# A change to a kernel

A Trainium2 kernel in raw Bass. Each change is traced through the code before it is run; then its result is given, and at the end why.

## The inputs

From the reference program:

~~~python
D_MODEL = 2048
BATCH = 1
SEQ = 512
DEPTH = 2
N_MIXERS = 2
N_A_LAYERS = (DEPTH + 1) // 2
N_B_LAYERS = DEPTH // 2
EPS = 1e-6
EXPAND = 2
CHUNK = 128
A_WIDTH = EXPAND * D_MODEL
A_GROUPS = 16
A_GROUP_DIM = A_WIDTH // A_GROUPS
B_HEAD_DIM = 128
B_HEADS = D_MODEL // B_HEAD_DIM
B_WIDTH = B_HEADS * B_HEAD_DIM
Q_BLOCK = 128
FORGET_BIAS_MEAN = 3.0
kernel_name = "hybrid_gmlp_fox_interleaved"
_drawn_inputs = setup_inputs
def setup_inputs(seed: int = 0) -> dict:
    key = jax.random.key(seed)
    ks = jax.random.split(key, 13)
    f32 = jnp.float32
    x = jax.random.normal(ks[0], (BATCH, SEQ, D_MODEL), f32)
    a_norm_g = 1.0 + 0.05 * jax.random.normal(ks[1], (N_A_LAYERS, D_MODEL), f32)
    a_w_in = jax.random.normal(ks[2], (N_A_LAYERS, D_MODEL, 3 * A_WIDTH), f32) * D_MODEL ** -0.5
    a_v_norm_g = 1.0 + 0.05 * jax.random.normal(ks[3], (N_A_LAYERS, A_WIDTH), f32)
    a_w_s = jax.random.normal(ks[4], (N_A_LAYERS, A_GROUPS, CHUNK, CHUNK), f32) * CHUNK ** -0.5
    a_b_s = 1.0 + 0.1 * jax.random.normal(ks[5], (N_A_LAYERS, A_GROUPS, CHUNK), f32)
    a_w_out = jax.random.normal(ks[6], (N_A_LAYERS, A_WIDTH, D_MODEL), f32) * A_WIDTH ** -0.5
    b_norm_g = 1.0 + 0.05 * jax.random.normal(ks[7], (N_B_LAYERS, D_MODEL), f32)
    b_w_in = jax.random.normal(ks[8], (N_B_LAYERS, D_MODEL, 4 * B_WIDTH + B_HEADS), f32) * D_MODEL ** -0.5
    b_f_bias = FORGET_BIAS_MEAN + 0.5 * jax.random.normal(ks[9], (N_B_LAYERS, B_HEADS), f32)
    b_q_norm_g = 1.0 + 0.05 * jax.random.normal(ks[10], (N_B_LAYERS, B_HEAD_DIM), f32)
    b_k_norm_g = 1.0 + 0.05 * jax.random.normal(ks[11], (N_B_LAYERS, B_HEAD_DIM), f32)
    b_w_out = jax.random.normal(ks[12], (N_B_LAYERS, B_WIDTH, D_MODEL), f32) * B_WIDTH ** -0.5
    return {"x": x, "a_norm_g": a_norm_g, "a_w_in": a_w_in, "a_v_norm_g": a_v_norm_g,
            "a_w_s": a_w_s, "a_b_s": a_b_s, "a_w_out": a_w_out,
            "b_norm_g": b_norm_g, "b_w_in": b_w_in, "b_f_bias": b_f_bias,
            "b_q_norm_g": b_q_norm_g, "b_k_norm_g": b_k_norm_g, "b_w_out": b_w_out}
def setup_inputs(seed=0):
    import zlib
    import numpy as np
    out = dict(_drawn_inputs(seed))
    spreads = {}
    factors = {'a_v_norm_g': 4.413, 'b_norm_g': 3.763, 'b_q_norm_g': 7.548, 'b_k_norm_g': 8.0}
    for name, (base, spread) in spreads.items():
        noise = np.random.default_rng([zlib.crc32(name.encode()), seed]).standard_normal(out[name].shape)
        drawn = base * np.exp(spread * noise) if base else spread * noise
        out[name] = __import__('jax').numpy.asarray(drawn.astype(out[name].dtype))
    for name, factor in factors.items():
        out[name] = (out[name] * factor).astype(out[name].dtype)
    return out
~~~

## The kernel

This version passes the check below. Parts that the changes do not touch are left out, as marked.

~~~python
from contextlib import ExitStack
import concourse.bass as bass
from concourse import mybir
F32 = mybir.dt.float32
F32R = mybir.dt.float32r
BF16 = mybir.dt.bfloat16
ACT = mybir.ActivationFunctionType
ALU = mybir.AluOpType
AX = mybir.AxisListType
ds = bass.ds
P = 128
EPS = 1e-6
def build_trunk(nc, x, a_norm_g, a_w_in, a_v_norm_g, a_w_s, a_b_s, a_w_out,
                b_norm_g, b_w_in, b_f_bias, b_q_norm_g, b_k_norm_g, b_w_out, out):
    SEQ, D = x.shape[1], x.shape[2]
    NT = SEQ // P
    KC = D // P
    AW = a_w_out.shape[1]
# ... lines 19 to 22 left out
    FB = 512
    HF = SEQ // 2
    NF = D // FB
    KP = KC // 2
    KY = AW // P
    VU = AW // (2 * FB)
    ZU = AW // FB
    NU = VU + ZU
# ... lines 31 to 35 left out
    STEPS = NU * 2 * KP
    B0 = NF * KY
    UB = NU
    KIND = ["qk", "vz", "qk", "vz", "qk", "vz", "vz", "qk"]
    HALVES = [(1, 2), (0, 1), (0, 1), (1, 0), (2, 0), (2, 3), (3, 2), (3, 3)]
    assert all(sorted(h[s] for h, n in zip(HALVES, KIND) if n == kind) == [0, 1, 2, 3]
               for kind in ("qk", "vz") for s in range(2)) and HALVES[-1] == (3, 3)
    NB_U = len(KIND)
    NUT = UB + NB_U
    HG = 4
# ... lines 46 to 48 left out
    K_ORDER = [list(range(KY))] * (NF - 1) + [K_LAST]
    assert sorted(K_LAST) == list(range(KY))
    x_t = x[0].rearrange("(t p) d -> p t d", p=P)
    out_t = out[0].rearrange("(t p) d -> p t d", p=P)
    a_v = a_w_in[0][:, AW:2 * AW].rearrange("r (u s c) -> r u s c", u=VU, s=2)
# ... lines 54 to 61 left out
    yT_dram = nc.dram_tensor("yT_rows", [KY - 4, P, SEQ], F32).ap()
# ... lines 63 to 66 left out
    with ExitStack() as ctx:
        base = (nc.sbuf_base + 31) // 32 * 32
        def at(name, offset, shape, dt=F32):
            return nc.alloc_sbuf_tensor_at(name, shape, dt, offset=base + offset)
        def sem(name):
            return ctx.enter_context(nc.semaphore(name))
        x1h = at("x1h", 0, [P, KP, 4 * HF], F32R)
        x1l = at("x1l", 32768, [P, KP, 4 * HF], F32R)
        x2h = at("x2h", 65536, [P, KP, 3 * HF], F32R)
        x2l = at("x2l", 90112, [P, KP, 3 * HF], F32R)
        z2 = at("z2", 90112, [P, KP, 3, HF])
        junk_x = at("junk_x", 188416, [P, NT, 2 * P])
        raw = at("raw", 114688, [P, 4, 4, FB])
        u_hi = at("u_hi", 147456, [P, 2, 4, FB], F32R)
        u_lo = at("u_lo", 163840, [P, 2, 4, FB], F32R)
        e1 = at("e1", 180224, [P, 2, FB])
        e57 = at("e57", 184320, [P, 2, FB])
# ... lines 84 to 89 stand in the diff
        junk_v = at("junk_v", 200704, [P, FB])
        ws_raw = at("ws_raw", 202752, [P, 4, P])
        t2 = at("t2", 204800, [P, 2, FB])
        yhl = at("yhl", 0, [P, KY - 4, 2, SEQ], F32R)
        ytail = at("ytail", 180224, [P, 4, 2, SEQ], F32R)
# ... lines 95 to 167 left out
        ps = [ctx.enter_context(nc.psum_tensor(f"ps{i}", [P, 4, 512], F32)) for i in range(2)]
        pP, pX, pY, pR = ps[0][:, 0:2, :], ps[0][:, 2:4, :], ps[1][:, 0:2, :], ps[1][:, 2:4, :]
# ... lines 170 to 178 left out
        step_done = sem("step_done")
# ... lines 180 to 200 left out
        s_ready = sem("s_ready")
        s2_ready = sem("s2_ready")
        s4_ready = sem("s4_ready")
        a22_ready = sem("a22_ready")
        x1h_ready = sem("x1h_ready")
        x1_ready = sem("x1_ready")
# ... lines 207 to 245 left out
        tile_used = sem("tile_used")
# ... lines 247 to 303 left out
        def first(u):
            return u == 0 or u == UB
        def halves_before(u):
            return u - 1 if u <= UB else u - 2
        def width_of(u, ph):
            return 4 if first(u) == (ph == 1) else 3
        def raw_of(g):
            return raw[:, g % 4, :, :] if g < STEPS else raw[:, 1 + (g - STEPS) % 3, :, :]
        def raw_wait(g):
# ... lines 313 to 318 stand in the diff
            own = u >= UB and KIND[u - UB] == "vz"
            return [(e1v if own else e1, c11_ready, 0, 1), (cA, c21_ready, 2, 1),
                    (eU, c12_ready, 0, 0), (e57v if own else e57, c22_ready, 2, 0)]
        buffers = products_of(0)
        def turns_before(u):
            return 4 * sum(KIND[b] == "vz" and KIND[b - 1] == "qk" for b in range(1, u - UB))
        def stores_before(u):
            return 4 * sum(KIND[b - 1] == "vz" for b in range(1, u - UB))
        def bank_of(h):
            if h % 2 or h == 0:
                pair, n = pR, (h + 1) // 2
            else:
                pair, n = pY, h // 2 - 1
# ... lines 332 to 344 left out
        def _(sp):
            def load_x(n):
# ... lines 347 to 351 left out
                sp.dma_start(stage[:, n % 3, :, :], x_t[:, :, c * 2 * P:(c + 1) * 2 * P]).then_inc(x_loaded[n % 3], 16)
            def weights(u, row):
                if u < VU:
                    return a_v[row:row + P, u, :, :]
                if u < NU:
                    return a_uz[row:row + P, :, (u - VU) * FB:(u - VU + 1) * FB]
                g0, g1 = HALVES[u - UB]
                c = (0 if KIND[u - UB] == "qk" else 2 * D) + g0 * FB
# ... lines 360 to 386 left out
            def load_y(k):
                if k < 2:
                    sp.wait_ge(t2_stored[k], VU * KP * 8 + ZU * KP * 8)
# ... lines 390 to 404 left out
            def load2(i):
                p, f, k = i // (2 * NF), i // 2 % NF, i % 2
                row = (2 * p + k) * HD
                if i >= R:
                    sp.wait_ge(lo_ready, B0 + i - R + 1)
# ... lines 410 to 450 left out
            for u in range(UB, NUT):
                for ph in range(2):
                    for k in range(KP):
                        if step_of(u, ph, k) >= STEPS + 3:
                            load_step(u, ph, k)
                        if u == NUT - 1 and ph == 1 and k >= 6:
                            for e in range(2):
                                f = 2 * (k - 6) + e
                                sp.wait_ge(step_done, step_of(u, 1, 3 * (k - 6) + 3))
# ... lines 460 to 470 left out
        def _(pool):
# ... lines 472 to 512 left out
            pool.wait_ge(ws_T_ready, VU)
            pool.dma_start(wsT_dram[:, 4 * VU - 4:4 * VU, :], ws_raw[:, :, :]).then_inc(ws_stored, 16)
            pool.wait_ge(ws_stored, VU * 16)
            pool.wait_ge(v_stored, VU * 8 * 16)
# ... lines 517 to 549 left out
            def store_products(u):
# ... lines 551 to 554 left out
                for i, ((buf, _, t0, _), t, ready, count) in enumerate(pieces):
                    pool.wait_ge(ready, n + count)
                    if u + 2 < NUT:
                        pool.wait_ge(step_done, step_of(u + 1, 0, 0) + i + 2)
                    else:
                        pool.wait_ge(step_done, step_of(u + 1, 0, min(i + 2, KP - 1)))
# ... lines 561 to 597 left out
            pool.wait_ge(step_done, step_of(NUT - 1, 1, 0))
# ... lines 599 to 617 left out
        def _(act):
# ... lines 619 to 622 left out
            act.activation(first_use[:, :], mhalf[:, 0:1], ACT.Copy)
            def high(u, ph, k):
                g, n = step_of(u, ph, k), width_of(u, ph)
                act.wait_ge(t_ready, g + 1)
                if g == STEPS:
                    act.wait_ge(step_done, STEPS)
                elif g == STEPS + 1:
                    act.wait_ge(tile_used, B0)
                elif g >= 2:
                    act.wait_ge(step_done, g - 1)
                if ph == 0 and k == 0 and not first(u):
                    act.activation(u_hi[:, u_of(g), 0:2, :], raw_of(g)[:, 0:2, :], ACT.Copy).then_inc(hi1_half, 1)
                    act.activation(u_hi[:, u_of(g), 2:4, :], raw_of(g)[:, 2:4, :], ACT.Copy).then_inc(hi1_ready, 1)
                else:
                    act.activation(u_hi[:, u_of(g), 0:n, :], raw_of(g)[:, 0:n, :], ACT.Copy).then_inc(hi1_ready, 1)
            def store_t2(u, k):
                q = u * KP + k
                act.wait_ge(t2_ready, q + 1)
# ... lines 641 to 663 stand in the diff
                    .then_inc(x1h_ready, 1)
# ... lines 665 to 672 stand in the diff
            def x_square(i):
# ... lines 674 to 683 stand in the diff
                                   accum_out=ssx8[:, t, c:c + 1]).then_inc(sq_ready, 1)
# ... lines 685 to 702 stand in the diff
                act.wait_ge(m7_done, u + 1)
                act.activation(p57[:, :, :], pX, ACT.Copy).then_inc(e7_ready, 1)
            def end_leave(u):
                act.wait_ge(m6_done, u + 1)
                if u == 0:
# ... lines 708 to 712 left out
                act.activation(eU[:, :, :], pP, ACT.Copy).then_inc(eU_ready, 1)
# ... lines 714 to 727 left out
            def z_gate(j, h):
                z, z_done, t0, _ = buffers[h]
                m, m_done, _, _ = buffers[2 + h]
                if h == 0:
                    if j == 0:
                        act.wait_ge(v_gained, 4 * VU)
                        act.wait_ge(ws_stored, VU * 16)
# ... lines 735 to 737 left out
                act.wait_ge(z_done, VU + j + 1)
                for t in range(2):
                    ins = act.activation(y0[:, t0 + t, :], z[:, t, :], ACT.Tanh, scale=hrstd_a[:, t0 + t:t0 + t + 1])
                ins.then_inc(tanh_ready, 1)
                act.wait_ge(m_done, VU + j + 1)
                for t in range(2):
                    ins = act.activation(m[:, t, :], m[:, t, :], ACT.Gelu_apprx_tanh,
                                         scale=rstd_a[:, t0 + t:t0 + t + 1])
                ins.then_inc(gelu_ready, 1)
            def v_scale(j, e):
# ... lines 748 to 752 left out
                for c in range(NT):
                    ins = act.activation(m[:, c, :], m[:, c, :], ACT.Copy, scale=vrstd[:, c:c + 1])
                ins.then_inc(v_scaled, 1)
            def y_leave(j, e):
                act.wait_ge(yA_psum, 2 * j + e + 1)
                act.activation((cA[:, :, :], y0[:, 0:2, :])[e], pR, ACT.Copy).then_inc(yA_out, 1)
            def y_high(k):
                act.wait_ge(y_loaded[k % 2], (k // 2 + 1) * 16)
                if k == 0:
                    act.wait_ge(step_done, STEPS - KP)
                elif k == KC:
                    act.wait_ge(step_done, STEPS)
                act.activation(yhl[:, k, 0, :], t2[:, k % 2, :], ACT.Copy).then_inc(yAh_ready, 1)
# ... lines 766 to 775 stand in the diff
                    high(0, 0, k + 1)
                else:
                    x_high2(0)
                    high(0, 1, 0)
                store_t2(0, k)
                if k + 1 < KP:
                    x_high1(k + 1)
                if k >= 6:
# ... lines 784 to 794 stand in the diff
                for ph in range(2):
                    for k in range(KP):
                        high(u, ph, k)
                        if ph == 0:
                            store_t2(u, k)
                            if k == 0:
                                end_leave(u - 1)
                                if u > VU + 1:
                                    y_leave(u - VU - 2, 1)
                            elif u <= VU:
                                if k <= 4:
                                    v_gate(u - 1, k - 1)
                            elif k == 2 or k == 3:
                                z_gate(u - VU - 1, k - 2)
                        else:
                            if k == 0:
                                middle_leave(u)
                            if u <= VU:
                                if k == 5:
                                    act.wait_ge(ws_psum, u)
                                    act.activation(ws_raw[:, :, :], pR[:, 0, :].rearrange("p (g t) -> p g t", g=4),
                                                   ACT.Copy).then_inc(ws_T_ready, 1)
                            elif k == 1 or k == 2:
                                v_scale(u - VU - 1, k - 1)
                            elif k == 7:
                                y_leave(u - VU - 1, 0)
                            if u == NU - 1 and k >= 1:
                                y_high(k - 1)
            def split(i):
                act.wait_ge(w_loaded[i % R], i // R * 16 + 16)
                if i >= R:
                    act.wait_ge(tile_used, i - R + 1)
                act.activation(w_hi[:, i % R, :], w_raw[:, i % R, :], ACT.Copy).then_inc(hi_ready, 1)
            def x_square_b(f, t):
# ... lines 829 to 833 left out
                if n == 0:
                    act.wait_ge(tile_used, B0 - KY + 4)
# ... lines 836 to 839 left out
            act.wait_ge(step_done, STEPS - 1)
            for i in range(LEAD):
                split(i)
            end_leave(NU - 1)
# ... lines 844 to 888 left out
            def qk_square(n, u, i):
                buf, done, t0, _ = products_of(u)[i]
# ... lines 891 to 903 left out
                for t in range(2):
                    ins = act.activation(stg[:, c % 2, t, :], buf[:, t, :], ACT.Square,
                                         scale=rstd[:, t0 + t, :])
                ins.then_inc(qk_squares, 1)
            def qk_turned(h):
# ... lines 909 to 916 left out
                act.activation(stg[:, h % 2, 1, :], pR[:, 1, :], ACT.Copy, scale=gk_col).then_inc(qkT_out, 1)
            def v_scale_b(u, i):
                buf, done, t0, _ = products_of(u)[2 + i]
                act.wait_ge(done, u + 1)
                for t in range(2):
                    ins = act.activation(buf[:, t, :], buf[:, t, :], ACT.Copy, scale=rstd[:, t0 + t, :])
                ins.then_inc(v_b, 1)
            def z_tanh(u, i):
                buf, done, t0, _ = products_of(u)[i]
# ... lines 926 to 933 left out
                for t in range(2):
                    ins = act.activation(stg[:, i, t, :], buf[:, t, :], ACT.Tanh, scale=hrstd[:, t0 + t:t0 + t + 1])
                ins.then_inc(tanh_b, 1)
            def wf_high():
                act.wait_ge(consts_loaded, 112)
                act.activation(wf_hi[:, :], wf_raw[:, :], ACT.Copy).then_inc(wf_hi_ready, 1)
# ... lines 940 to 963 left out
            def probs_turned(h):
                one, two = bank_of(h)
                act.wait_ge(probsT_psum, h + 1)
                for b, bank in enumerate((one, two)):
                    ins = act.activation(probs_T[:, side_of(h), b * 4 * P:(b + 1) * 4 * P], bank, ACT.Copy)
                ins.then_inc(probsT_ready, 1)
            def last_turned(h):
                one, _ = bank_of(h)
# ... lines 972 to 974 left out
            def y_high_b(h):
                one, _ = bank_of(h)
# ... lines 977 to 979 left out
                act.activation(y_of(h)[:, 0, :], one, ACT.Copy).then_inc(yh_ready, 1)
# ... lines 981 to 1019 left out
            def split2(i):
                act.wait_ge(w_loaded[i % R], (B0 + i) // R * 16 + 16)
                if i >= R:
                    act.wait_ge(tile2_used, i - R + 1)
                act.activation(w2_hi[:, i % R, :], w2_raw[:, i % R, :], ACT.Copy).then_inc(hi_ready, 1)
            def own_turned(r):
# ... lines 1026 to 1028 left out
                act.activation(qkT_of(h)[:, 1, :], pX[:, 1, :], ACT.Copy, scale=gk_col).then_inc(qkT_out, 1)
# ... lines 1030 to 1069 left out
        def _(pe):
            def product(dst, hi, lo, g, pos, first, last, more=False):
                s = u_of(g)
                for t in range(2):
                    a, b = hi[:, t * P:(t + 1) * P], lo[:, t * P:(t + 1) * P]
                    pe.matmul(dst[:, t, :], a, u_hi[:, s, pos, :], start=first, stop=False, skip_group_check=more)
                    pe.matmul(dst[:, t, :], a, u_lo[:, s, pos, :], start=False, stop=False, skip_group_check=more)
                    mm = pe.matmul(dst[:, t, :], b, u_hi[:, s, pos, :], start=False, stop=last, skip_group_check=more)
                return mm
            def x1(k, s):
                return x1h[:, k, s * HF:(s + 1) * HF], x1l[:, k, s * HF:(s + 1) * HF]
            def x2(k, s):
                return x2h[:, k, s * HF:(s + 1) * HF], x2l[:, k, s * HF:(s + 1) * HF]
            def wait_pR(u):
                if u <= VU + 1 and u > 1:
                    pe.wait_ge(ws_T_ready, u - 1)
                elif VU + 1 < u < NU:
                    pe.wait_ge(yA_out, (u - VU - 1) * 2)
# ... lines 1088 to 1093 left out
            def first_half(u, k):
                g, one, end = step_of(u, 0, k), k == 0, k == KP - 1
                pe.wait_ge(lo1_ready, g + 1)
                if u == 0:
                    pe.wait_ge(x1_ready, k + 1)
                elif u == UB:
# ... lines 1100 to 1106 stand in the diff
                    pe.wait_ge(z_ready, 2 * KP - 2)
                elif one and u > 0:
                    pe.wait_ge(c21_ready, u)
                mm = product(pX, *x1(k, 0), g, 0, one, end)
                if end:
# ... lines 1112 to 1132 stand in the diff
                pe.wait_ge(lo1_ready, g + 1)
                if u == 0:
                    pe.wait_ge(x2_ready, k + 1)
                elif u == UB:
                    pe.wait_ge(x2_ready, KP + k + 1)
                if one:
                    pe.wait_ge(e1_ready, u + 1)
                mm = product(pP, *x2(k, 0), g, 2, False, end, True)
                if end:
# ... lines 1142 to 1144 left out
                mm = product(pX, *x2(k, 2), g, 1, False, end, True)
                if end:
                    mm.then_inc(m4_done, 1)
                if one:
                    pe.wait_ge(e57_ready, u + 1)
                mm = product(pY, *x2(k, 1), g, 0, False, end, True)
                if first(u):
                    if end:
# ... lines 1153 to 1166 stand in the diff
                pe.wait_ge(ws_masked, u)
                pe.wait_ge(c11_ready, u + 1)
                for g in range(4):
                    mm = pe.transpose(pR[:, 0, g * P:(g + 1) * P], ws_raw[:, g, :], ident[:, :])
                mm.then_inc(ws_psum, 1)
            def mix(j, e):
                if e == 0:
                    pe.wait_ge(c11_ready, VU + j + 2 if j < ZU - 1 else NU)
# ... lines 1175 to 1182 left out
            def turn_y(j, e, free):
# ... lines 1184 to 1186 left out
                for f in range(2):
                    for t in range(NT):
                        c = e * GD + f * P
                        mm = pe.transpose(pR[:, f, t * P:(t + 1) * P], y0[:, t, c:c + P], ident[:, :])
# ... lines 1191 to 1203 left out
            for u in range(1, NU):
                for k in range(KP):
                    first_half(u, k)
                for k in range(KP):
                    second_half(u, k)
                    if u <= VU:
                        if k == 3:
                            turn_ws(u)
                    elif k == 1 or k == 3:
                        mix(u - VU - 1, k // 2)
# ... lines 1214 to 1216 left out
            def tile(i, S, hi, lo, start, stop):
# ... lines 1218 to 1224 left out
                mm.then_inc(tile_used, 1)
            def turn_x(k):
# ... lines 1227 to 1232 left out
                dst = pX if c < KP - 2 else pR
                for e in range(2):
                    for t in range(NT):
                        o = (2 * c % 4 + e) * P
                        mm = pe.transpose(dst[:, e, t * P:(t + 1) * P], acc[c // 2][:, t, o:o + P], ident[:, :])
                mm.then_inc(x_turned, 1)
            for f in range(NF):
                if f == 0:
                    pe.wait_ge(eU_ready, NU)
                    pe.wait_ge(c21_ready, NU)
                elif f == 1:
                    pe.wait_ge(c12_ready, NU)
# ... lines 1245 to 1247 left out
                for i, k in enumerate(K_ORDER[f]):
                    if f == 0:
                        if k < KY - 4:
                            pe.wait_ge(yAl_ready, k + 1)
                        else:
                            pe.wait_ge(tail_l, (k - KY + 4) // 2 + 1)
                    y = yhl[:, k, :, :] if k < KY - 4 else ytail[:, k - KY + 4, :, :]
                    tile(f * KY + i, f % 2, y[:, 0, :], y[:, 1, :], i == 0, i == KY - 1)
# ... lines 1256 to 1264 left out
            def turn_head(h, u, dst):
                (k1, *_), (k2, *_), (q1, *_), (q2, *_) = products_of(u)
                c = h % HG * HD
                for s, halves in enumerate(((q1, q2), (k1, k2))):
                    for t in range(NT):
                        mm = pe.transpose(dst[:, s, t * P:(t + 1) * P], halves[t // 2][:, t % 2, c:c + HD],
                                          ident[:, :])
                mm.then_inc(qkT_psum, 1)
            def forget_rstd(u):
                pe.wait_ge(c11_ready, u + 1)
                pe.wait_ge(rstd_ready, 1)
                for t in range(NT):
                    mm = pe.transpose(pR[0:H, 1, t * P:(t + 1) * P], rstd[:, t, :].broadcast_to([P, H]),
                                      ident[:, :])
                mm.then_inc(rstdT_psum, 1)
            def forget(ks):
                pe.wait_ge(wf_hi_ready, 2)
                pe.wait_ge(wf_lo_ready, 2)
                for k in ks:
                    c = 2 * k
# ... lines 1285 to 1291 stand in the diff
                        pe.matmul(o, w[0], a[0], start=(k == 0 and n == 0), stop=False, skip_group_check=True)
                        pe.matmul(o, w[0], a[1], start=False, stop=False, skip_group_check=True)
                        mm = pe.matmul(o, w[1], a[0], start=False, stop=(k == KP - 1 and n == 4),
                                       skip_group_check=True)
                if ks[-1] == KP - 1:
# ... lines 1297 to 1302 left out
            def score(h):
                one, two = bank_of(h)
# ... lines 1305 to 1318 left out
                score_row(h, 2, two, 0)
                score_row(h, 0, two, 3 * P).then_inc(scores, 1)
            def score_last(h):
                one, _ = bank_of(h)
                pe.wait_ge(logits, 3 * h + 1)
                score_row(h, 1, one, 0).then_inc(last_scores, 1)
            def turn_probs(h):
                one, two = bank_of(h)
                pe.wait_ge(probs_ready, 3 * h + 3)
                pe.wait_ge(last_logits, h + 1)
                for b in range(8):
                    mm = pe.transpose((one, two)[b // 4][:, b % 4 * P:(b % 4 + 1) * P],
                                      probs[:, side_of(h), b * P:(b + 1) * P], ident[:, :])
                mm.then_inc(probsT_psum, 1)
            def turn_last(h):
                one, _ = bank_of(h)
# ... lines 1335 to 1340 left out
            def attend(h):
                _, two = bank_of(h)
# ... lines 1343 to 1353 left out
            def turn_yb(h):
                one, _ = bank_of(h)
# ... lines 1356 to 1403 left out
            def half_block(p, f, th):
# ... lines 1405 to 1413 left out
                dst = (pP, pX)[th]
                for k in range(2):
                    n = (p * NF + f) * 2 + k
                    pe.wait_ge(lo_ready, B0 + n + 1)
# ... lines 1418 to 1464 left out
        def _(dve):
# ... lines 1466 to 1480 left out
            def low_halves(u):
                g = step_of(u, 0, 0)
                for i, (done, count) in enumerate(((hi1_half, halves_before(u) + 1), (hi1_ready, g + 1))):
                    r = slice(2 * i, 2 * i + 2)
                    dve.wait_ge(done, count)
                    ins = dve.tensor_tensor(u_lo[:, u_of(g), r, :], raw_of(g)[:, r, :],
                                            u_hi[:, u_of(g), r, :].bitcast(F32), ALU.subtract)
                ins.then_inc(lo1_ready, 1)
            def low(u, ph, k):
                g, n = step_of(u, ph, k), width_of(u, ph)
                dve.wait_ge(hi1_ready, g + 1)
                dve.tensor_tensor(u_lo[:, u_of(g), 0:n, :], raw_of(g)[:, 0:n, :],
                                  u_hi[:, u_of(g), 0:n, :].bitcast(F32), ALU.subtract).then_inc(lo1_ready, 1)
# ... lines 1494 to 1506 stand in the diff
                    dve.wait_ge(tile_used, B0 - KY + 12 + 2 * min(c, KP - 3))
# ... lines 1508 to 1513 stand in the diff
                dve.tensor_tensor(x2l[:, c, :].rearrange("p (s t) -> p s t", s=3), z2[:, c, :, :],
                                  x2h[:, c, :].rearrange("p (s t) -> p s t", s=3).bitcast(F32), ALU.subtract)\
                    .then_inc(x2_ready, 1)
            def x_stats_a():
                dve.wait_ge(sq_ready, KP * NT)
                dve.tensor_reduce(msx_a[:, 0, :], ssx8[:, :, :], AX.X, ALU.add).then_inc(means_ready, 1)
                dve.wait_ge(means_ready, 1)
                dve.tensor_scalar(msx_a[:, 1, :], msx_a[:, 0, :], 1.0 / D, EPS, ALU.mult, ALU.add)\
                    .then_inc(means_ready, 1)
                dve.wait_ge(rstda_ready, 1)
                dve.tensor_scalar(hrstd_a[:, :], rstd_a[:, :], 0.5, None, ALU.mult).then_inc(hrstda_ready, 1)
            def sum_57(u):
                e = products_of(u)[3][0]
                dve.wait_ge(e7_ready, u + 1)
                if first(u):
                    dve.wait_ge(step_done, step_of(u, 1, 0))
                else:
                    dve.wait_ge(m5_done, u if u < UB else u - 1)
                dve.tensor_tensor(e[:, :, :], e[:, :, :], pY, ALU.add).then_inc(e57_ready, 1)
            def sum_11(u):
                e = products_of(u)[0][0]
                dve.wait_ge(e1_ready, u + 1)
                dve.wait_ge(step_done, step_of(u + 1, 0, 0) if first(u) else step_of(u, 1, 0))
                dve.tensor_tensor(e[:, :, :], e[:, :, :], pR, ALU.add).then_inc(c11_ready, 1)
            def sums_end(u):
# ... lines 1539 to 1542 left out
                elif u <= VU:
                    dve.wait_ge(v_stored, u * 128)
                elif u < NU:
                    dve.wait_ge(yA_stored[0], (u - VU) * 16)
# ... lines 1547 to 1549 left out
                dve.scalar_tensor_tensor(e[:, :, :], e[:, :, :], -1.0, eU[:, :, :], ALU.mult, ALU.subtract)\
                    .then_inc(c22_ready, 1)
                if first(u):
                    dve.wait_ge(m3_done, 1 if u == 0 else 2)
                else:
                    dve.wait_ge(step_done, step_of(u + 1, 0, 0))
                dve.scalar_tensor_tensor(eU[:, :, :], eU[:, :, :], -1.0, pY, ALU.mult, ALU.subtract)\
                    .then_inc(c12_ready, 1)
            def v_gain(i, b):
                buf, _, t0, n1 = buffers[b]
                dve.wait_ge(vg_loaded, i * 16 + 16)
                dve.wait_ge(vsq_ready, (4 * i + b + 1) * 2)
                dve.tensor_tensor(buf[:, :, :], buf[:, :, :], vg_row[:, n1:n1 + 1, :].broadcast_to([P, 2, FB]), ALU.mult)\
                    .then_inc(v_gained, 1)
            def v_stats():
                dve.tensor_reduce(vms[:, 0, :], vsq[:, :, :], AX.X, ALU.add).then_inc(means_ready, 1)
                dve.wait_ge(means_ready, 3)
                dve.tensor_scalar(vms[:, 1, :], vms[:, 0, :], 1.0 / AW, EPS, ALU.mult, ALU.add).then_inc(means_ready, 1)
            def z_silu(j, h):
                t0 = 2 * h
                dve.wait_ge(tanh_ready, 2 * j + h + 1)
                dve.scalar_tensor_tensor(y0[:, t0:t0 + 2, :], y0[:, t0:t0 + 2, :], 1.0, buffers[h][0][:, :, :],
                                         ALU.add, ALU.mult).then_inc(silu_ready, 1)
            def z_times_u(j, h):
# ... lines 1574 to 1576 left out
                for t in range(2):
                    ins = dve.scalar_tensor_tensor(y0[:, t0 + t, :], y0[:, t0 + t, :], hrstd_a[:, t0 + t:t0 + t + 1],
                                                   buffers[2 + h][0][:, t, :], ALU.mult, ALU.mult)
                if h == 1:
                    ins.then_inc(y0_ready, 1)
            def mix_leave(j, e):
# ... lines 1583 to 1587 left out
                dve.scalar_tensor_tensor(m, pR_c, bs_col[:, g:g + 1], m, ALU.add, ALU.mult).then_inc(y_ready, 1)
            def y_low(k):
                dve.wait_ge(yAh_ready, k + 1)
                dve.tensor_tensor(yhl[:, k, 1, :], t2[:, k % 2, :], yhl[:, k, 0, :].bitcast(F32), ALU.subtract)\
                    .then_inc(yAl_ready, 1)
            def tail_low(e):
                dve.wait_ge(tail_h, e + 1)
                dve.tensor_tensor(ytail[:, 2 * e:2 * e + 2, 1, :], pR, ytail[:, 2 * e:2 * e + 2, 0, :].bitcast(F32),
                                  ALU.subtract).then_inc(tail_l, 1)
            dve.wait_ge(rows_T, 1)
# ... lines 1598 to 1603 stand in the diff
                    sums(0, 0, k + 1)
# ... lines 1605 to 1614 stand in the diff
                    sums(0, 1, k + 1)
                else:
                    sums(1, 0, 0)
# ... lines 1618 to 1626 stand in the diff
            for u in range(1, NU):
                for k in range(KP):
                    if k + 1 < KP:
                        sums(u, 0, k + 1)
                        sum_t2(u, k + 1)
                    else:
                        sums(u, 1, 0)
                    if k == 0:
# ... lines 1635 to 1638 left out
                        low(u, 0, 1)
                    elif k > 1:
                        low(u, 0, k)
                    if k == 0:
                        continue
                    if u <= VU:
                        if 2 <= k <= 5:
                            v_gain(u - 1, k - 2)
                        elif u == VU and k == 6:
                            v_stats()
                    elif 4 <= k <= 7:
                        (z_silu, z_times_u)[(k - 4) % 2](u - VU - 1, (k - 4) // 2)
                for k in range(KP):
                    if k + 1 < KP:
                        sums(u, 1, k + 1)
                    elif u + 1 < NU:
                        sums(u + 1, 0, 0)
                    low(u, 1, k)
                    if k == KP - 1 and u + 1 < NU:
# ... lines 1658 to 1662 left out
                    elif u > VU and (k == 3 or k == 5):
                        mix_leave(u - VU - 1, (k - 3) // 2)
                    if u == NU - 1 and k >= 1:
                        y_low(k - 1)
            def split(i):
                dve.wait_ge(hi_ready, i + 1)
                dve.tensor_tensor(w_lo[:, i % R, :], w_raw[:, i % R, :], w_hi[:, i % R, :].bitcast(F32),
                                  ALU.subtract).then_inc(lo_ready, 1)
            def add_out(f):
                dve.wait_ge(tile_used, (f + 1) * KY)
# ... lines 1673 to 1676 left out
                for b in range(2):
                    o = acc[f][:, 2 * b:2 * b + 2, :]
                    ins = dve.tensor_tensor(o, ps[f % 2][:, 2 * b:2 * b + 2, :], o, ALU.add)
                    if f == NF - 1:
                        ins.then_inc(sum3_out, 1)
                if f < NF - 1:
                    ins.then_inc(sum_out, 1)
            def x_means():
# ... lines 1685 to 1687 left out
                dve.tensor_scalar(msx[:, 1, :], msx[:, 0, :], 1.0 / D, EPS, ALU.mult, ALU.add).then_inc(means_ready, 1)
                dve.wait_ge(consts_loaded, 96)
                dve.scalar_tensor_tensor(gk_col, qg_col, -SCALE, kg_col, ALU.mult, ALU.mult).then_inc(gain_ready, 1)
            dve.wait_ge(step_done, STEPS - 1)
# ... lines 1692 to 1737 left out
            for k in range(KP):
# ... lines 1739 to 1750 left out
                elif k == 6:
                    dve.wait_ge(rstd_ready, 1)
                    dve.tensor_scalar(hrstd[:, :], rstd[:, :, 0], 0.5, None, ALU.mult).then_inc(hrstd_ready, 1)
# ... lines 1754 to 1760 left out
            def qk_mean(n, i):
                dve.wait_ge(qkss_ready, 4 * n + QK_ORDER.index(i) + 1)
                dve.tensor_scalar(qkms[:, i, :], qkss[:, i, :, :].rearrange("p t h -> p (t h)"), 1.0 / HD, EPS,
                                  ALU.mult, ALU.add).then_inc(qkms_ready, 1)
            def qk_norm(n, u, i):
                buf, _, t0, _ = products_of(u)[i]
# ... lines 1767 to 1769 left out
                dve.tensor_tensor(r, r, rstd[:, t0:t0 + 2, :].broadcast_to([P, 2, HG]), ALU.mult).then_inc(qkr_scaled, 1)
                dve.wait_ge(qkr_scaled, c)
                m = buf[:, :, :].rearrange("p t (h d) -> p (t h) d", d=HD)
                for t in range(2):
                    ins = dve.tensor_tensor(m[:, t * HG:(t + 1) * HG, :], m[:, t * HG:(t + 1) * HG, :],
                                            qkr[:, i, t, :, :].broadcast_to([P, HG, HD]), ALU.mult)
                ins.then_inc(qk_normed, 1)
# ... lines 1777 to 1782 left out
            def wf_low():
# ... lines 1784 to 1786 left out
                dve.scalar_tensor_tensor(wfn_lo[:, :].rearrange("p (k h) -> p k h", h=H),
                                         wf_raw[:, :].rearrange("p (k e h) -> p k e h", e=2, h=H)[:, :, 0, :], -1.0,
                                         wfn_hi[:, :].rearrange("p (k h) -> p k h", h=H).bitcast(F32),
                                         ALU.mult, ALU.subtract).then_inc(wf_lo_ready, 1)
            def forget_rows():
                dve.wait_ge(own_stored, 64)
                dve.wait_ge(rstdT_psum, 1)
                dve.tensor_copy(rstd_row, pR[0:H, 1, :]).then_inc(f_step, 1)
            def forget_leave():
                dve.wait_ge(f_psum, 1)
                dve.wait_ge(f_step, 1)
                dve.tensor_tensor(f_lin, pR[0:H, 0, :], rstd_row, ALU.mult).then_inc(f_step, 1)
                dve.wait_ge(f_step, 2)
                dve.tensor_scalar(f_min, f_lin, fb_col[0:H, :], 0.0, ALU.add, ALU.min).then_inc(f_step, 1)
            def forget_sums():
                dve.wait_ge(f_act, 3)
                dve.wait_ge(f_step, 3)
                dve.tensor_tensor(f_log, f_min, f_abs, ALU.subtract).then_inc(f_step, 1)
                dve.memset(f_one, 1.0).then_inc(f_step, 1)
                dve.wait_ge(f_step, 5)
                dve.tensor_tensor_scan(cum_T, f_one, f_log, 0.0, ALU.mult, ALU.add).then_inc(cumT_ready, 1)
            def row_logits(h):
                one, two = bank_of(h)
# ... lines 1810 to 1817 left out
            def last_row_logits(h):
                one, _ = bank_of(h)
# ... lines 1820 to 1824 left out
            def row_scales(h):
# ... lines 1826 to 1830 left out
                dve.tensor_tensor(rinv[:, s, :], rinv[:, s, :], hrstd[:, :], ALU.mult).then_inc(rinv_ready, 1)
            def gate_head(h):
                _, two = bank_of(h)
# ... lines 1834 to 1838 left out
                for t in range(NT):
                    ins = dve.scalar_tensor_tensor(yb[:, e, t, :], two[:, t * P:(t + 1) * P], rinv[:, s, t:t + 1],
                                                   vz[:, p % 2, 1, t, e * HD:(e + 1) * HD], ALU.mult, ALU.mult)
                ins.then_inc(yb_ready, 1)
            def y_low_b(h):
                one, _ = bank_of(h)
# ... lines 1845 to 1907 left out
            def split2(i):
                dve.wait_ge(hi_ready, B0 + i + 1)
                dve.tensor_tensor(w2_lo[:, i % R, :], w2_raw[:, i % R, :], w2_hi[:, i % R, :].bitcast(F32),
                                  ALU.subtract).then_inc(lo_ready, 1)
            def add_half(m):
# ... lines 1913 to 1920 left out
                dve.tensor_tensor(o, (pP, pX)[th], o, ALU.add).then_inc(half_added, 1)
# ... lines 1922 to 1983 left out
~~~

## The check

Each version is built for the chip and then run in the instruction-level simulator with its race detector on. The run must end, and the outputs must be finite and agree with the reference within bounds. A version can fail by a data race, a semaphore race, a deadlock, NaN or inf, wrong values, a read of memory that it has not written, or a refusal by the build. The simulator fills memory that was never written with NaN and refuses most reads of bytes that still belong to an earlier tile.

## Change 1, to the kernel above

~~~diff
--- before.py
+++ after.py
@@ -84,6 +84,7 @@
         eU = at("eU", 188416, [P, 2, FB])
         cA = at("cA", 192512, [P, 2, FB])
         zs = at("zs", 180224, [P, 2, 6, HF])
+        whole = at("whole", 65536, [P, 12288])
         stage = at("stage", 192512, [P, 3, NT, 2 * P])
         y0 = at("y0", 196608, [P, NT, FB])
         vg_row = at("vg_row", 196608, [P, 2, FB])
@@ -313,6 +314,11 @@
             if g < STEPS:
                 return raw_loaded[g % 4], (g // 4 + 1) * 32
             return rawb_loaded[(g - STEPS) % 3], ((g - STEPS) // 3 + 1) * 32
+        def two(a, b, n):
+            return bass.AP(whole[:, :].tensor, a // 4, [[12288, P], [(b - a) // 4, 2], [1, n]])
+        def parts(k):
+            x, z = 3072 * k, 24576 + 3072 * k
+            return x, z, whole[:, (x + 2048) // 4:(x + 3072) // 4], whole[:, (z + 2048) // 4:(z + 3072) // 4]
         def u_of(g):
             return g % 2 if g < STEPS else (g + 1) % 2
         def products_of(u):
@@ -641,23 +647,32 @@
                 act.dma_start(t2_dram[k, :, :], t2[:, q % 2, :]).then_inc(t2_stored[q % 2], 16)
             def x_leave(k):
                 act.wait_ge(x_turned, k + 1)
-                if k >= 2:
+                if k >= KP + 2:
                     act.wait_ge(x1_ready, k - 1)
                     act.wait_ge(s4_ready, k - 1)
                 if k == KP:
                     act.wait_ge(tile_used, B0 - KY + 4)
                 c, gain = k % KP, a_gain if k < KP else b_gain
                 turned = pX if KP <= k < 2 * KP - 2 else pR
+                if k < KP:
+                    x, z, _, _ = parts(k)
+                    dst = two(x + 2048, z + 1024, HF), two(x + 1024, z + 2048, HF)
+                else:
+                    dst = zs[:, k % 2, 3:5, :], zs[:, k % 2, 1:6:4, :]
                 for e in range(2):
-                    ins = act.activation(zs[:, k % 2, 2 + e:5 + e:2, :],
-                                         turned[:, e, :].rearrange("p (h t) -> p h t", h=2),
+                    ins = act.activation(dst[e], turned[:, e, :].rearrange("p (h t) -> p h t", h=2),
                                          ACT.Copy, scale=gain[:, 2 * c + e:2 * c + e + 1])
                 ins.then_inc(z_ready, 1)
             def x_high1(k):
                 c = k % KP
                 act.wait_ge(z_ready, k + 1)
-                if k >= KP:
-                    act.wait_ge(tile_used, B0 - KY + 10 + 2 * c + 1)
+                if k < KP:
+                    x, z, _, _ = parts(k)
+                    act.wait_ge(s_ready, k + 1)
+                    act.activation(x1h[:, c, :].rearrange("p (b t) -> p b t", b=2), two(x, z, 2 * HF), ACT.Copy)\
+                        .then_inc(x1h_ready, 1)
+                    return
+                act.wait_ge(tile_used, B0 - KY + 10 + 2 * c + 1)
                 act.activation(z2[:, c, 2, :], zs[:, k % 2, 5, :], ACT.Copy).then_inc(a22_ready, 1)
                 act.wait_ge(s_ready, k + 1)
                 act.activation(x1h[:, c, :].rearrange("p (s t) -> p s t", s=4), zs[:, k % 2, 0:4, :], ACT.Copy)\
@@ -665,8 +680,8 @@
             def x_high2(k):
                 c = k % KP
                 act.wait_ge(s4_ready, k + 1)
-                act.wait_ge(a22_ready, k + 1)
                 if k >= KP:
+                    act.wait_ge(a22_ready, k - KP + 1)
                     act.wait_ge(tile_used, B0)
                 act.activation(x2h[:, c, :].rearrange("p (s t) -> p s t", s=3), z2[:, c, :, :], ACT.Copy)\
                     .then_inc(x2h_ready, 1)
@@ -674,10 +689,7 @@
                 n = KP - 3 + i
                 c = n % KP
                 act.wait_ge(x_loaded[n % 3], (n // 3 + 1) * 16)
-                if i == 0:
-                    act.wait_ge(x1_ready, KP)
-                    act.wait_ge(s4_ready, KP)
-                else:
+                if i > 0:
                     act.wait_ge(sq_ready, i * NT)
                 for t in range(NT):
                     act.activation(junk_x[:, t, :], stage[:, n % 3, t, :], ACT.Square,
@@ -685,18 +697,18 @@
             def middle_leave(u):
                 (p1, *_), _, _, (p57, *_) = products_of(u)
                 act.wait_ge(m1_done, u + 1)
-                if first(u):
-                    act.wait_ge(x1_ready, KP if u == 0 else 2 * KP)
-                    act.wait_ge(s4_ready, KP if u == 0 else 2 * KP)
-                elif u <= VU:
+                if u == UB:
+                    act.wait_ge(x1_ready, 2 * KP)
+                    act.wait_ge(s4_ready, 2 * KP)
+                elif 0 < u <= VU:
                     act.wait_ge(v_stored, u * 128)
-                elif u < NU:
+                elif VU < u < NU:
                     act.wait_ge(y0_ready, u - VU)
-                elif KIND[u - UB] == "qk":
+                elif u > UB and KIND[u - UB] == "qk":
                     act.wait_ge(qkT_psum, turns_before(u))
                 elif u == UB + 1:
                     act.wait_ge(x2_stored[NF - 1], 16)
-                else:
+                elif u > UB:
                     act.wait_ge(own_stored, 16 * stores_before(u + 1))
                     act.wait_ge(cum_stored, 16)
                 act.activation(p1[:, :, :], pP, ACT.Copy).then_inc(e1_ready, 1)
@@ -766,10 +778,10 @@
             def tail_high(e):
                 act.wait_ge(yA_psum, 2 * ZU - 1 + e)
                 act.activation(ytail[:, 2 * e:2 * e + 2, 0, :], pR, ACT.Copy).then_inc(tail_h, 1)
+            high(0, 0, 0)
             act.wait_ge(cols_ready, 1)
             x_leave(0)
             x_high1(0)
-            high(0, 0, 0)
             for k in range(KP):
                 if k + 1 < KP:
                     x_leave(k + 1)
@@ -784,11 +796,10 @@
                     x_square(k - 6)
             middle_leave(0)
             x_high2(1)
-            x_high2(2)
             for k in range(1, KP):
                 high(0, 1, k)
-                if k + 2 < KP:
-                    x_high2(k + 2)
+                if k + 1 < KP:
+                    x_high2(k + 1)
                 if k < 7:
                     x_square(k + 1)
             for u in range(1, NU):
@@ -1100,7 +1111,7 @@
                     pe.wait_ge(x1_ready, KP + k + 1)
                 elif one:
                     pe.wait_ge(eU_ready, u)
-                mm = product(pP, *x1(k, 2), g, 2, one, end)
+                mm = product(pP, *x1(k, 3), g, 2, one, end)
                 if end:
                     mm.then_inc(m1_done, 1)
                 if one and u == UB:
@@ -1112,21 +1123,21 @@
                     mm.then_inc(m7_done, 1)
                 if one and u > 0 and not first(u) and not first(u - 1):
                     wait_pR(u)
-                    product(pR, *x1(k, 3), g, 3, one, end)
+                    product(pR, *x1(k, 1), g, 3, one, end)
                     pe.wait_ge(c12_ready, u)
-                    product(pY, *x1(k, 1), g, 1, one, end).then_inc(step_done, 1)
+                    product(pY, *x1(k, 2), g, 1, one, end).then_inc(step_done, 1)
                     return
                 if one and u == UB:
                     pe.wait_ge(sum3_out, 1)
                 elif one and u > 0:
                     pe.wait_ge(c12_ready, u)
-                mm = product(pY, *x1(k, 1), g, 1, one, end)
+                mm = product(pY, *x1(k, 2), g, 1, one, end)
                 if end and not first(u):
                     mm.then_inc(m5_done, 1)
                 if not first(u):
                     if one:
                         wait_pR(u)
-                    mm = product(pR, *x1(k, 3), g, 3, one, end)
+                    mm = product(pR, *x1(k, 1), g, 3, one, end)
                 mm.then_inc(step_done, 1)
             def second_half(u, k):
                 g, one, end = step_of(u, 1, k), k == 0, k == KP - 1
@@ -1153,14 +1164,15 @@
                         mm.then_inc(m3_done, 1)
                     if one:
                         pe.wait_ge(z_ready, KP if u == 0 else 2 * KP)
-                    mm = product(pR, *x1(k, 3), g, 3, one, end)
+                    mm = product(pR, *x1(k, 1), g, 3, one, end)
                 mm.then_inc(step_done, 1)
             def turn(k):
                 pe.wait_ge(x_loaded[k % 3], (k // 3 + 1) * 16)
                 pe.wait_ge(z_ready, k)
                 for e in range(2):
-                    for t in range(NT):
-                        mm = pe.transpose(pR[:, e, t * P:(t + 1) * P], stage[:, k % 3, t, e * P:(e + 1) * P],
+                    for n in range(NT):
+                        t = n if e else (n + 2) % NT
+                        mm = pe.transpose(pR[:, e, n * P:(n + 1) * P], stage[:, k % 3, t, e * P:(e + 1) * P],
                                           ident[:, :])
                 mm.then_inc(x_turned, 1)
             def turn_ws(u):
@@ -1285,7 +1297,7 @@
                     w0, w1 = ((wf_hi[:, (c + e) * H:(c + e + 1) * H], wf_lo[:, (c + e) * H:(c + e + 1) * H])
                               for e in range(2))
                     wn = wfn_hi[:, k * H:(k + 1) * H], wfn_lo[:, k * H:(k + 1) * H]
-                    terms = [(0, w0, x1(k, 2)), (0, w1, x1(k, 3)), (1, w0, x1(k, 2)), (1, wn, x1(k, 0)),
+                    terms = [(0, w0, x1(k, 3)), (0, w1, x1(k, 1)), (1, w0, x1(k, 3)), (1, wn, x1(k, 0)),
                              (1, w1, x2(k, 2))]
                     for n, (half, w, a) in enumerate(terms):
                         o = pR[0:H, 0, half * HF:(half + 1) * HF]
@@ -1494,13 +1506,24 @@
             def x_sums(k):
                 c, z = k % KP, zs[:, k % 2, :, :]
                 dve.wait_ge(z_ready, k + 1)
-                dve.tensor_tensor(z[:, 0:2, :], z[:, 2:6:3, :], z[:, 4:5, :].broadcast_to([P, 2, HF]), ALU.subtract)\
+                if k < KP:
+                    x, zz, a21, _ = parts(k)
+                    dve.tensor_tensor(two(x, zz, HF), whole[:, (zz + 1024) // 4:(zz + 3072) // 4]
+                                      .rearrange("p (s t) -> p s t", s=2),
+                                      a21.rearrange("p (s t) -> p s t", s=1).broadcast_to([P, 2, HF]), ALU.subtract)\
+                        .then_inc(s_ready, 1)
+                    dve.wait_ge(x1h_ready, k + 1)
+                    dve.tensor_tensor(x1l[:, c, :].rearrange("p (b t) -> p b t", b=2), two(x, zz, 2 * HF),
+                                      x1h[:, c, :].rearrange("p (b t) -> p b t", b=2).bitcast(F32), ALU.subtract)\
+                        .then_inc(x1_ready, 1)
+                    return
+                dve.tensor_tensor(z[:, 0:3:2, :], z[:, 3:6:2, :], z[:, 4:5, :].broadcast_to([P, 2, HF]), ALU.subtract)\
                     .then_inc(s_ready, 1)
                 dve.wait_ge(s_ready, k + 1)
                 dve.scalar_tensor_tensor(z2[:, c, 0, :], z[:, 0, :], -1.0, z[:, 5, :], ALU.mult, ALU.subtract)\
                     .then_inc(s2_ready, 1)
                 dve.wait_ge(s2_ready, k + 1)
-                dve.scalar_tensor_tensor(z2[:, c, 1, :], z[:, 3, :], -1.0, z2[:, c, 0, :], ALU.mult, ALU.subtract)\
+                dve.scalar_tensor_tensor(z2[:, c, 1, :], z[:, 1, :], -1.0, z2[:, c, 0, :], ALU.mult, ALU.subtract)\
                     .then_inc(s4_ready, 1)
                 dve.wait_ge(x1h_ready, k + 1)
                 if k >= KP:
@@ -1508,6 +1531,14 @@
                 dve.tensor_tensor(x1l[:, c, :].rearrange("p (s t) -> p s t", s=4), z[:, 0:4, :],
                                   x1h[:, c, :].rearrange("p (s t) -> p s t", s=4).bitcast(F32), ALU.subtract)\
                     .then_inc(x1_ready, 1)
+            def x_sums2(k):
+                x, _, _, a22 = parts(k)
+                dve.wait_ge(x1_ready, k + 1)
+                dve.scalar_tensor_tensor(z2[:, k, 0, :], whole[:, x // 4:x // 4 + HF], -1.0, a22, ALU.mult,
+                                         ALU.subtract).then_inc(s2_ready, 1)
+                dve.wait_ge(s2_ready, k + 1)
+                dve.scalar_tensor_tensor(z2[:, k, 1, :], whole[:, x // 4 + HF:x // 4 + 2 * HF], -1.0, z2[:, k, 0, :],
+                                         ALU.mult, ALU.subtract).then_inc(s4_ready, 1)
             def x_low2(k):
                 c = k % KP
                 dve.wait_ge(x2h_ready, k + 1)
@@ -1598,6 +1629,7 @@
             dve.tensor_copy(cols[:, :], ps[0][:, 0, 0:3 * KC]).then_inc(cols_ready, 1)
             sums(0, 0, 0)
             sum_t2(0, 0)
+            low(0, 0, 0)
             x_sums(0)
             for k in range(KP):
                 if k + 1 < KP:
@@ -1605,10 +1637,14 @@
                     sum_t2(0, k + 1)
                 else:
                     sums(0, 1, 0)
-                low(0, 0, k)
+                if k > 0:
+                    low(0, 0, k)
                 if k + 1 < KP:
                     x_sums(k + 1)
-                else:
+                if k == KP - 2:
+                    x_sums2(0)
+                elif k == KP - 1:
+                    x_sums2(1)
                     x_low2(0)
             for k in range(KP):
                 if k + 1 < KP:
@@ -1618,9 +1654,10 @@
                 low(0, 1, k)
                 if k == 0:
                     sum_57(0)
-                    x_low2(1)
                 if k + 2 < KP:
-                    x_low2(k + 2)
+                    x_sums2(k + 2)
+                if k + 1 < KP:
+                    x_low2(k + 1)
                 if k == 7:
                     x_stats_a()
             sum_t2(1, 0)
~~~

### Trace

1. The hunks, in order (KP = 8, HF = 256, UB = NU).
- `whole`: new F32 name over bytes 65536 to 114688, the span of `x2h` (65536) and `x2l`/`z2` (90112).
- `two`, `parts`: two-block patterns into `whole`.
- `x_leave`: WAR waits now for `k >= KP + 2`; for k < KP it writes `whole`; the `zs` slots of layer B are permuted.
- `x_high1`: k < KP reads `whole` and no longer increments `a22_ready`.
- `x_high2`: `a22_ready` wait only for k >= KP, count `k - KP + 1`.
- `x_square`, `middle_leave`: `x1_ready`/`s4_ready` waits dropped for i = 0 and u = 0.
- ACT order: `high(0,0,0)` earlier; `x_high2` one step later.
- PE: `x1` slots 2, 3, 1 become 3, 1, 2, also in `forget`; `turn` rotates the token tiles for e = 0.
- DVE: new branch of `x_sums`, new `x_sums2`, `low(0,0,0)` earlier, `x_low2` later.

2. Addresses. `z2[:, c]` is 3·256·4 = 3072 bytes at 90112 + 3072c, which is offset 24576 + 3072c in `whole`: `z` of `parts(c)`. `x` = 3072c is `x2h[:, c]`. For k = 7, z + 3072 = 49152 = 12288·4, the end of the row. `two` has dim 0 stepping one row and a later step of 6144 ± 256 elements, inside the row and inside 16 bits, as the Trainium skill, "SBUF — State Buffer", requires. Does offset `a // 4` miss the base? It is relative to `whole[:, :].tensor`, which is placed at 65536. No new space is taken.

3. Contents, old layout. Call e = 0 halves A11 (tokens 0–255) and A21 (256–511), e = 1 halves A12, A22. The old `2 + e:5 + e:2` gave slot 2 = A11, 4 = A21, 3 = A12, 5 = A22. The old subtraction gave slot 0 = A11 − A21, slot 1 = A22 − A21. Old `x1` = [A11−A21, A22−A21, A11, A12]; `z2` = [−s0−A22, −A12−z2_0, A22].

4. New layout, k < KP. `t = (n + 2) % NT` for e = 0 gives t = 2, 3, 0, 1, so `pR[:,0]` holds A21 then A11. `dst[0]` puts A21 at x+2048 and A11 at z+1024. `dst[1]` puts A12 at x+1024 and A22 at z+2048, which is `z2[:, k, 2]`, so the dropped copy is covered. `x_sums`: input `zz+1024..zz+3072` = [A11, A22], minus `a21`, written to x+0 and zz+0. `two(x, z, 2*HF)` reads [A11−A21, A12, A22−A21, A11]. Old slot 2 is now 3, old 3 is now 1, old 1 is now 2: exactly the PE renumbering. `x_sums2` writes z+0 = −(x+0) − A22, then z+1024 = −A12 − z2_0, the formulas of step 3.

5. New layout, k >= KP. `turn_x` is unrotated. `zs[3:5]` = A11, A21; `zs[1:6:4]` = slots 1, 5 = A12, A22. `z[0:3:2]` = slots 0, 2 = (slots 3, 5) − slot 4. Slots 0:4 then match step 4, and `z[:,1]` is A12. `forget` terms map 2→3 and 3→1 consistently.

6. Does `x_sums2(k)` overwrite z+0 and z+1024 under a reader? Readers are DVE's `s_ready` op, ACT's `x_high1(k)` and DVE's `x1l` op. `dve.wait_ge(x1_ready, k + 1)` waits for the `x1l` op, which waited `x1h_ready >= k + 1`, whose op waited `s_ready >= k + 1`. That chain also orders the `x1l` read after the `s_ready` write, and `z_ready` comes first. The second op waits `s2_ready`.

7. Does `x_high2(k)` overwrite x..x+3072 too soon? Its readers are those of step 6 plus both ops of `x_sums2(k)`. `act.wait_ge(s4_ready, k + 1)` covers them all. Its read of A22, written by ACT's own `x_leave(k)`, is ordered through `z_ready`, then DVE, then `s4_ready`; this replaces the removed `a22_ready` wait. `x_low2(k)` waits `x2h_ready >= k + 1` and works in place on `z2`.

8. Counts. `s2_ready`/`s4_ready`: `x_sums2` runs for 0 (k = 6), 1 (k = 7), then 2..7 in the second loop: 8 increments, so layer B's `k + 1` = 9..16 holds. `x2_ready`: `x_low2` 0, then 1..7. `x2h_ready`: 0, 1, then 2..7 for k = 1..6. `a22_ready`: layer A adds none, so k = 8 waits 1 and k = 15 waits 8; no other printed line waits on it.

9. Deadlock at the turn of the halves? ACT at k = 7 runs `x_high2(0)`, needing `s4_ready >= 1`. DVE at k = 6 needs `high(0,0,6)` and `x_high1(7)`, both issued in ACT trips 5 and 6, then `x_sums2(0)`. DVE at k = 7: `x_sums2(1)` needs `x1_ready >= 2`, `x_low2(0)` needs `x_high2(0)`. ACT `middle_leave(0)` needs `m1_done`, which needs only `low(0,0,7)` and `x1_ready >= 8`. Second loop: `x_high2(2)` needs `x_sums2(2)` in DVE trip 0, behind `sum_57(0)`, which needs `step_done >= 8` and `e7_ready`, both earlier. DVE trip k: `x_low2(k+1)` needs `x_high2(k+1)` of ACT trip k, which needs `x_sums2(k+1)` of DVE trip k−1. ACT `high(0,1,k)` needs PE step k−2, which needs `x_low2(k-2)`. Every edge points to an earlier trip or to earlier work of the same trip.

10. Moved starts. `high(0,0,0)` waits `t_ready >= 1` before `cols_ready`. DVE increments `cols_ready` first, then `sums(0,0,0)`, whose body is left out. `low(0,0,0)` waits `hi1_ready >= 1`, now ACT's first increment, ahead of `x_leave(0)`. No printed line makes either depend on `z_ready`.

11. Removed waits. They guarded `zs` (180224 to 192512), which overlaps `e1`, `e57`, `eU` and `junk_x` (188416, 4096 bytes). Layer A no longer touches `zs`, so `x_square(0)` is the first access to `junk_x`, and `middle_leave(0)` the first to `e1` and `e57`. Later `x_square(i)` wait `sq_ready`. In the rewritten chain u = 0 takes no branch; u = UB+1 keeps the old order of tests. PSUM `pR` reuse in `turn` keeps `pe.wait_ge(z_ready, k)`.

12. Layer B edges. `x_leave(8)` and `x_leave(9)` lose `x1_ready`/`s4_ready >= 7, 8`, which referred to layer A readers of `zs`, now gone. `tile_used` at k = KP stays. From k = 10: `x1_ready >= 9` is the read of slot 0 by k = 8.

13. Legality. ACT writes F32 to SBUF in 3-D patterns from PSUM; DVE inputs all start at partition 0. `x2h` and `x2l` bytes are also written as F32 under `whole`, but the last writer before each matmul read is the F32R op of `x_high2` or `x_low2`. On a builder rule for earlier F32 writers the Trainium skill does not say; each printed matmul operand has an F32R producer.

14. Weighing. Values map exactly, counts agree, no wait cycle appears. The riskiest new access is `x_high2(k)` writing `x2h[:, k]` over bytes that `x_sums2(k)` reads under `whole`; `act.wait_ge(s4_ready, k + 1)` closes it. The remaining risk is the build's handling of the hand-built pattern and the F32 alias of `x2h`. The forecast is a pass.

Verdict before the run: it passes the check (chance of passing: 77 in 100).

### Result

The version read memory that it had not written, or went out of bounds.

~~~text
RuntimeError: Attempt to read data for sbuf tensor z2_53 (id: 10) accessed memory that's potentially conflicting with
  - whole_63 (line 70, 
~~~

## Trying a fix

The message is cut after `line 70, `. It refuses a read through `z2_53` of bytes held by `whole_63`; id 10 belongs to z2 and line 70 to the entry for whole. In layer A, `x_leave` writes A22 through `two(..., z + 2048, HF)`. For k = 0 that is 65536 + 24576 + 2048 = 92160, the first byte of `z2[:, 0, 2, :]`. `x_sums2` claims only slots 0 and 1 through `z2`. Then `x_high2` reads all three slots through `z2`; `x_low2` repeats the slip. The change set this off by replacing the old copy into slot 2 with this alias. A repair needs one name from write to read. Writing A22 through `z2` would break the `whole` read in `x_sums`, so layer A's `x_sums2`, `x_high2` and `x_low2` should use `whole`.

~~~diff
--- before.py
+++ after.py
@@ -320,4 +320,9 @@
             x, z = 3072 * k, 24576 + 3072 * k
             return x, z, whole[:, (x + 2048) // 4:(x + 3072) // 4], whole[:, (z + 2048) // 4:(z + 3072) // 4]
+        def z2_of(k):
+            if k >= KP:
+                return z2[:, k - KP, :, :]
+            z = parts(k)[1] // 4
+            return whole[:, z:z + 3 * HF].rearrange("p (s t) -> p s t", s=3)
         def u_of(g):
             return g % 2 if g < STEPS else (g + 1) % 2
@@ -684,5 +689,5 @@
                     act.wait_ge(a22_ready, k - KP + 1)
                     act.wait_ge(tile_used, B0)
-                act.activation(x2h[:, c, :].rearrange("p (s t) -> p s t", s=3), z2[:, c, :, :], ACT.Copy)\
+                act.activation(x2h[:, c, :].rearrange("p (s t) -> p s t", s=3), z2_of(k), ACT.Copy)\
                     .then_inc(x2h_ready, 1)
             def x_square(i):
@@ -1535,13 +1540,13 @@
                 x, _, _, a22 = parts(k)
                 dve.wait_ge(x1_ready, k + 1)
-                dve.scalar_tensor_tensor(z2[:, k, 0, :], whole[:, x // 4:x // 4 + HF], -1.0, a22, ALU.mult,
+                dve.scalar_tensor_tensor(z2_of(k)[:, 0, :], whole[:, x // 4:x // 4 + HF], -1.0, a22, ALU.mult,
                                          ALU.subtract).then_inc(s2_ready, 1)
                 dve.wait_ge(s2_ready, k + 1)
-                dve.scalar_tensor_tensor(z2[:, k, 1, :], whole[:, x // 4 + HF:x // 4 + 2 * HF], -1.0, z2[:, k, 0, :],
+                dve.scalar_tensor_tensor(z2_of(k)[:, 1, :], whole[:, x // 4 + HF:x // 4 + 2 * HF], -1.0, z2_of(k)[:, 0, :],
                                          ALU.mult, ALU.subtract).then_inc(s4_ready, 1)
             def x_low2(k):
                 c = k % KP
                 dve.wait_ge(x2h_ready, k + 1)
-                dve.tensor_tensor(x2l[:, c, :].rearrange("p (s t) -> p s t", s=3), z2[:, c, :, :],
+                dve.tensor_tensor(x2l[:, c, :].rearrange("p (s t) -> p s t", s=3), z2_of(k),
                                   x2h[:, c, :].rearrange("p (s t) -> p s t", s=3).bitcast(F32), ALU.subtract)\
                     .then_inc(x2_ready, 1)
~~~

All three layer A slots are now written and read as `whole` until `x_low2` replaces them as `x2l`, so the refused mixture of names disappears. Layer B still writes and reads `z2`. Addresses, instruction order, semaphore counts and space are unchanged. The 768-element slice ends at most at 12288, inside `whole`. The remaining risk is a later fault hidden by the early stop, such as a race or a left-out use; a pass is likely. Chance of passing: 85 in 100.

The patched version passed the check.

The pass confirms the name mix-up as the fault: one name now covers slot 2 of layer A from write to last read. The patch only quiets the check: bytes, values, waits and order stay as in the failing version, and nothing is given up. The patched version was not run on a chip, and no hunk was tested alone.

## Why change 1 failed

The deciding rule comes from the check's description and the message: most reads are refused where the bytes still belong to another tensor's name. In the passing kernel `act.activation(z2[:, c, 2, :], zs[:, k % 2, 5, :], ACT.Copy)` wrote that slot under `z2`; the change returns before it for k < KP. By the code only the checker objects, since `z_ready` through `s4_ready` order the write before the read.

The trace in hindsight. Step 4 went wrong at "A22 at z+2048, which is `z2[:, k, 2]`, so the dropped copy is covered." The address is right, but equal bytes were taken to suffice, and the name of the writer was not asked. The printed code showed it: `two` builds on `whole[:, :].tensor`, while `x_high2` still reads `z2[:, c, :, :]`.

Step 7 visited this very read and closed it on ordering alone. Step 13 asked for the last writer only at the matmul operands. The list of risks in step 14 therefore left out the reads under `z2`, and its forecast fell.

The deciding steps that hold are 2 for the addresses, 4 and 5 for the value mapping, 7 for the order and 8 for the counts. The hand-built pattern and the F32 alias of `x2h`, the remaining risks of step 14, are still in the patched version, which passed.

To carry over. When a change writes SBUF through a new alias, list for every later read under the old name (here `z2`) the last writer of each slice and the name it used. Most reads under the old name of a slice last written through the alias are refused by the simulator even when address and order are right.
